# A change to a kernel

A Trainium2 kernel in Tile. Each change is traced through the code before it is run; then its result is given, and at the end why.

## The inputs

From the reference program:

~~~python
D_MODEL = 1024
BATCH = 1
SEQ = 128
DEPTH = 1
DEC_BATCH = 1
DEC_SEQ = 1024
PAST_LEN = 128
GRID_W = 64
HEAD_SIZE = 64
D_RWKV = D_MODEL // 2
N_HEADS_RWKV = D_RWKV // HEAD_SIZE
D_CONV = D_MODEL // 2
CONV_WIDTH = 3
LORA_DECAY = 64
LORA_ICLR = 64
D_FF = 2816
N_DIR = 2
N_MOD = 9
N_NORMS = 6
EPS_RMS = 1e-6
EPS_GN = 64e-5
HALF_STEP = 0.5
D_IN = 4 * D_RWKV + 3 * D_CONV + 2 * D_MODEL
kernel_name = "bidir_rwkv7_shortconv_macaron_prefix_dit_step"
_first_inputs = setup_inputs
_narrow_inputs = setup_inputs
~~~

The reference program's inputs, by name, type and shape:

~~~text
x_prompt: float32 [1, 128, 1024]
x_sample: float32 [1, 1024, 1024]
c: float32 [1, 1024]
state_rwkv: float32 [1, 1, 2, 8, 64, 64]
c_ctx: float32 [1024]
w_mod: float32 [1, 1024, 9216]
b_mod: float32 [1, 9216]
norm_g: float32 [1, 6, 1024]
ffn1_w13: float32 [1, 1024, 5632]
ffn1_w2: float32 [1, 2816, 1024]
ffn2_w13: float32 [1, 1024, 5632]
ffn2_w2: float32 [1, 2816, 1024]
w_in: float32 [1, 1024, 5632]
mu_shift: float32 [1, 2, 2, 1024]
decay_w0: float32 [1, 2, 512]
decay_w1: float32 [1, 2, 1024, 64]
decay_w2: float32 [1, 2, 64, 512]
iclr_a0: float32 [1, 2, 512]
iclr_a1: float32 [1, 2, 1024, 64]
iclr_a2: float32 [1, 2, 64, 512]
k_k: float32 [1, 512]
k_a: float32 [1, 512]
r_k: float32 [1, 8, 64]
gn_gain: float32 [1, 512]
gn_bias: float32 [1, 512]
conv_w: float32 [1, 3, 512]
conv_b: float32 [1, 512]
w_branch_a: float32 [1, 512, 1024]
w_branch_b: float32 [1, 512, 1024]
w_out: float32 [1, 1024, 1024]
~~~

## The kernel

This version passes the check below. Parts that the changes do not touch are left out, as marked.

~~~python
from contextlib import ExitStack
import numpy as np
import concourse.bass as bass
import concourse.tile as tile
from concourse import mybir
from concourse._compat import with_exitstack
F32 = mybir.dt.float32
F32R = mybir.dt.float32r
I32 = mybir.dt.int32
AF = mybir.ActivationFunctionType
ALU = mybir.AluOpType
AX = mybir.AxisListType
PSUM = bass.MemoryType.PSUM
DRAM = bass.MemoryType.DRAM
D = 1024
NCTX = 128
NLAT = 1024
T = NCTX + NLAT
FF = 2816
CDEC = float(np.exp(-0.5))
NT = 3
TW = T // NT
LEAD = 3000
SEGS = [[(0, 128, 0), (128, 384, 1)], [(0, 384, 1)], [(0, 384, 1)]]
C_ID, C_BO, C_MF, C_MB, C_SM, C_SEL, C_ONE, C_E, C_N = 0, 128, 256, 384, 512, 772, 774, 776, 856
# ... lines 26 to 49 left out
def body(ctx: ExitStack, tc: tile.TileContext, I: dict, y_prompt, y_sample, new_state):
    nc = tc.nc
    V, G, S, PE, SP = nc.vector, nc.gpsimd, nc.scalar, nc.tensor, nc.sync
    def pool(stack, name, bufs=1, space=None):
        kw = {} if space is None else {"space": space}
        return stack.enter_context(tc.tile_pool(name=name, bufs=bufs, **kw))
    per = pool(ctx, "per")
# ... lines 57 to 66 left out
        return psp.tile([128, TW], F32, name=name, tag=tag, bufs=1 if tag in ("yy", "oc") else 2)
# ... lines 68 to 71 left out
    ident = cst[:, C_ID:C_ID + 128]
    bones = cst[:, C_BO:C_BO + 128]
    masks = [cst[:, C_MF:C_MF + 128], cst[:, C_MB:C_MB + 128]]
# ... lines 75 to 92 left out
    rkvd = [[dram.tile([128, T], F32, name=f"rkvd{i}_{p}") for p in range(4)] for i in range(3)]
    thd_ = [[[dram.tile([128, T], F32, name=f"thd{d}{i}{p}") for p in range(4)] for i in range(2)] for d in range(2)]
    kkd = [dram.tile([128, T], F32, name=f"kkd{p}") for p in range(4)]
# ... lines 96 to 106 left out
        S.activation(out=hi, in_=src, func=AF.Copy)
        V.tensor_tensor(out=lo, in0=src, in1=hi.bitcast(F32), op=ALU.subtract)
    def load_w(src, nk):
        out = []
        with tc.high_priority(offset=LEAD):
            for k0 in range(0, nk, 4):
                n = min(4, nk - k0)
                st = wp["st"].tile([128, 4, 128], F32, name="wst", tag="wst")
# ... lines 115 to 132 left out
        V.tensor_scalar(out=h, in0=x, scalar1=-0.5, scalar2=None, op0=ALU.mult)
        V.tensor_scalar(out=y.bitcast(I32), in0=x.bitcast(I32), scalar1=1, scalar2=None, op0=ALU.arith_shift_right)
        V.tensor_scalar(out=y.bitcast(I32), in0=y.bitcast(I32), scalar1=-1, scalar2=0x5F3759DF, op0=ALU.mult, op1=ALU.add)
# ... lines 136 to 142 left out
        V.tensor_scalar(out=x, in0=ps[:, :n], scalar1=scale, scalar2=eps, op0=ALU.mult, op1=ALU.add)
        return newton(x, n)
    def compact(sq, n, rhs, nr, scale, eps, tag="sc"):
        ps = psp.tile([128, 16], F32, name="cps", tag=tag, bufs=1 if tag == "oc" else 2)
# ... lines 147 to 150 left out
        ps = psp.tile([128, TW], F32, name="bcps", tag="sc")
# ... lines 152 to 154 left out
        S.activation(out=bc, in_=ps, func=AF.Copy)
# ... lines 156 to 171 left out
    def sq_acc(ssum, src, first, tag="t", eng=G):
# ... lines 173 to 195 left out
    def mod_direct(mp, hc):
        ps = psp.tile([128, 512], F32, name="mps", tag="sq")
        for k0 in range(0, 8, 2):
            st = mp.tile([128, 2, 512], F32, name="wmod", tag="wmod")
# ... lines 200 to 202 left out
        row = mp.tile([2, 512], F32, name="mrow", tag="mst", bufs=3)
        S.activation(out=row, in_=ps[0:2], func=AF.Copy)
        ps = psp.tile([128, 4, 2], F32, name="mpt", tag="sq")
# ... lines 206 to 209 left out
        V.tensor_tensor(out=mod[:, j0:j0 + n], in0=ps, in1=BM[:, j0:j0 + n].unsqueeze(2).to_broadcast([128, n, 2]), op=ALU.add)
    def mod_half(mp, hc):
        acc = [mp.tile([128, 512], F32, name=f"macc{c}", tag=f"macc{c}", bufs=1) for c in range(2)]
        for k in range(8):
            st = mp.tile([128, 512], F32, name="wmod", tag="mst", bufs=3)
# ... lines 215 to 231 left out
    def mod_pre(name, n, jscale):
        t_ = per.tile([128, 8, 2], F32, name="g_" + name)
        V.scalar_tensor_tensor(out=t_, in0=chunk_(jscale), scalar=1.0, in1=ng(n), op0=ALU.add, op1=ALU.mult)
        return t_
    def mod_post(name, n, jgate, f):
        t_ = per.tile([128, 8, 2], F32, name="p_" + name)
        V.scalar_tensor_tensor(out=t_, in0=chunk_(jgate), scalar=f, in1=ng(n), op0=ALU.mult, op1=ALU.mult)
        return t_
    GROUPS = [3] * 6 + [4]
    def ffn(ap_, op_, sp, w13, w2, lead, between, done, each=None):
# ... lines 242 to 244 left out
        for gi, gn in enumerate(GROUPS):
            first, last = gi == 0, gi == len(GROUPS) - 1
            A = {}
# ... lines 248 to 288 left out
    with ExitStack() as ph:
        op_ = pool(ph, "outp", 1)
        sp = pool(ph, "sp", 1)
        with ExitStack() as p0:
            xr_p = pool(p0, "xr", 2)
            mdp = pool(p0, "md", 4)
            X = [[op_.tile([128, TW], F32, name=f"x{k}_{t}", tag=f"o{k}_{t}") for t in range(NT)] for k in range(8)]
            rows = xr_p.tile([16, 128], F32, name="rows0", tag="crow")
# ... lines 297 to 306 left out
            PE.transpose(ps[:, 0:120], rows1[0:120], ident[0:120, 0:120])
            V.tensor_copy(par[:, 0:120], ps[:, 0:120])
            rows = xr_p.tile([128, 128], F32, name="rows2", tag="xrow2", bufs=1)
            r0 = 0
            for nm, pat, n in (("decay_w0", "d (p q) -> (d p) q", 8), ("iclr_a0", "d (p q) -> (d p) q", 8), ("k_k", "(p q) -> p q", 4),
# ... lines 312 to 314 left out
                a = a.rearrange("(p h) q -> p (h q)", h=2) if pat is None else a.rearrange(pat, q=128)
                G.dma_start(rows[r0:r0 + n], a)
                r0 += n
            def x_third(t):
                xs = sp.tile([128, 16], F32, name="xs", tag="xs", bufs=3)
                for i in range(3 * t, 3 * t + 3):
                    xr = xr_p.tile([128, D], F32, name="xr", tag="xr", bufs=3)
                    SP.dma_start(xr, I["x_prompt"][0] if i == 0 else I["x_sample"][0, (i - 1) * 128:i * 128])
                    for hf in range(2):
                        junk = psp.tile([128, 512], F32, name="xsq", tag="yy", bufs=1)
                        S.activation(out=junk, in_=xr[:, hf * 512:(hf + 1) * 512], func=AF.Square, accum_out=xs[:, 8 * hf + i - 3 * t:8 * hf + i - 3 * t + 1])
                    off = (i % 3) * 128
                    for hf in range(2):
                        ps = psp.tile([128, 4, 128], F32, name="ptx", tag="mm")
                        for k in range(4):
                            PE.transpose(ps[:, k], xr[:, (hf * 4 + k) * 128:(hf * 4 + k + 1) * 128], ident)
                        for k in range(4):
                            if k % 2:
                                V.tensor_copy(X[hf * 4 + k][t][:, off:off + 128], ps[:, k])
                            else:
                                S.activation(out=X[hf * 4 + k][t][:, off:off + 128], in_=ps[:, k], func=AF.Copy)
                V.tensor_tensor(out=xs[:, 0:3], in0=xs[:, 0:3], in1=xs[:, 8:11], op=ALU.add)
                V.tensor_scalar(out=xs[:, 0:3], in0=xs[:, 0:3], scalar1=1.0 / D, scalar2=1e-6, op0=ALU.mult, op1=ALU.add)
# ... lines 338 to 345 left out
            prenorm(0, [X[k][0] for k in range(8)], bcs[0], g0, chunk_(0))
            for t in (1, 2):
                rs0 = x_third(t)
                prenorm(t, [X[k][t] for k in range(8)], bcast(rs0, sp), g0, chunk_(0))
            ps = psp.tile([128, 128], F32, name="pr2", tag="sc")
            PE.transpose(ps[:, 0:r0], rows[0:r0], ident[0:r0, 0:r0])
            V.tensor_copy(par[:, 128:128 + r0], ps[:, 0:r0])
            for k in range(8):
                for t in range(NT):
                    SP.dma_start(xd[k][t], X[k][t])
# ... lines 356 to 371 left out
    with ExitStack() as ph:
# ... lines 373 to 377 left out
        def rows_of(name, tag, src, k, eng):
            ps = psp.tile([128, 3, 128], F32, name="pfl", tag="sc")
            for i in range(3):
                PE.transpose(ps[:, i], src[:, i * 128:(i + 1) * 128], ident)
            dst = hp.tile([128, 3, 128], F32, name=name, tag=f"{tag}{k}_0")
            if eng is S:
                S.activation(out=dst, in_=ps, func=AF.Copy)
            else:
                V.tensor_copy(dst, ps)
            return dst
        def between(f):
            if f == 1:
                env["p5"] = mod_post("5", 5, 8, 0.5)
        xt, ot = [], []
        def each(m, o):
            a = tmp("of")
            for lo, hi, c in SEGS[2]:
                S.activation(out=a[:, lo:hi], in_=o[:, lo:hi], func=AF.Copy, scale=env["p5"][:, m, c:c + 1])
            ot.append(rows_of("ot", "hl", a, m, V))
# ... lines 397 to 406 stand in the diff
                    x = tmp("xf")
                    SP.dma_start(x, xd[k][2])
                    xt.append(rows_of("xt", "hh", x, k, S))
            postnorm(t, O, ss, env["p5"], False, False, xpool, sp)
            for i in range(3):
                tt = 3 * t + i
                orow = sp.tile([128, D], F32, name="orow", tag="orow", bufs=2)
                for hf in range(2):
                    ps = psp.tile([128, 4, 128], F32, name="pto", tag="sc")
                    for k in range(4):
                        PE.transpose(ps[:, k], O[hf * 4 + k][t][:, i * 128:(i + 1) * 128], ident)
                    S.activation(out=orow[:, hf * 512:(hf + 1) * 512], in_=ps.rearrange("p a b -> p (a b)"), func=AF.Copy)
                SP.dma_start(y_prompt[0] if tt == 0 else y_sample[0, (tt - 1) * 128:tt * 128], orow)
        ffn(ap_, op_, sp, I["ffn2_w13"][0], I["ffn2_w2"][0], [(0, 1), (2,)], between, done, each)
def mixer(nc, tc, pool, env):
    class E:
        pass
    e = E()
    e.__dict__.update(env)
    V, G, S, PE, SP, I = e.V, e.G, e.S, e.PE, e.SP, e.I
    split, load_w, dense, hx, newton, compact = e.split, e.load_w, e.dense, e.hx, e.newton, e.compact
    ident, bones, masks, smask, sel, ones, per = e.ident, e.bones, e.masks, e.smask, e.sel, e.ones, e.per
    unit = e.unit
    rkvd, thd_, kkd, bvd, gd, gad, gbd, yad, cbvd, xd = e.rkvd, e.thd_, e.kkd, e.bvd, e.gd, e.gad, e.gbd, e.yad, e.cbvd, e.xd
    hh, hl = e.hh, e.hl
    dram = e.dram
    def small(name, n):
        return per.tile([128, n], F32, name=name)
    hw0, ha0 = small("hw0", 8), small("ha0", 8)
    V.tensor_scalar(out=hw0, in0=e.W0, scalar1=0.5, scalar2=None, op0=ALU.mult)
    V.tensor_scalar(out=ha0, in0=e.A0, scalar1=0.5, scalar2=None, op0=ALU.mult)
    c1, c0, c02 = small("c1", 4), small("c0", 4), small("c02", 4)
# ... lines 439 to 444 stand in the diff
    cw2, cb2 = small("cw2", 12), small("cb2", 4)
    V.tensor_scalar(out=cw2, in0=e.CW_, scalar1=0.5, scalar2=None, op0=ALU.mult)
    V.tensor_scalar(out=cb2, in0=e.CB_, scalar1=0.5, scalar2=None, op0=ALU.mult)
    w_in = I["w_in"][0]
    NI = 18
    nd = [dram.tile([2, 16, 1024], F32, name=f"nd{i}") for i in range(NI)]
    xdd = [dram.tile([2, 16, 1024], F32, name=f"xdd{i}") for i in range(NI)]
    with ExitStack() as ph:
        st = pool(ph, "scan_static")
        sc = pool(ph, "scan", 1)
        s2 = pool(ph, "scan2", 2)
        q2 = pool(ph, "q2", 2)
        q1 = pool(ph, "q1", 1)
        ps_, tmp = e.psp, e.tmp
        SG = st.tile([128, 4, 65], F32, name="sg")
# ... lines 460 to 469 stand in the diff
            cnt[key] += 1
            return lst[(cnt[key] - 1) % len(lst)]
        def proj(col, evac, ts=range(NT)):
            w = load_w(w_in[:, col:col + 128], 8)
            for t in ts:
                ps = ps_.tile([128, TW], F32, name="pj", tag="mm")
                dense(ps, w, 8, hx(t))
                evac(t, ps)
        def to_dram(dst, func=AF.Copy, mk=None, **kw):
            def f(t, ps):
                o = mk() if mk else tmp("fso", tag="s")
                S.activation(out=o, in_=ps, func=func, **kw)
                SP.dma_start(dst[:, t * TW:(t + 1) * TW], o)
            return f
        def job_rkv(p, parts=(range(NT),)):
            for ts in parts:
                for i in range(3):
                    proj(i * 512 + p * 128, to_dram(rkvd[i][p]), ts)
        def job_g(p):
            proj(1536 + p * 128, to_dram(gd[p], AF.Tanh, scale=0.5))
        def job_gate(m):
            proj(3584 + m * 128, to_dram(gad[m], AF.Tanh, scale=0.5))
            proj(3584 + 1024 + m * 128, to_dram(gbd[m], AF.Tanh, scale=0.5))
        def job_conv(j):
            u_ = {}
            def ev_cc(t, ps):
                u_[t] = tmp("ccs")
                S.activation(out=u_[t], in_=ps, func=AF.Copy)
            def ev_xc(t, ps):
# ... lines 499 to 501 left out
                S.activation(out=c, in_=u, func=AF.Identity, scale=cw2[:, 4 + j:5 + j], bias=cb2[:, j:j + 1])
                segs = [(0, 1, 128), (128, 4, 64)] if t == 0 else [(0, 6, 64)]
                for o, n, w_ in segs:
                    uu = u[:, o:o + n * w_].rearrange("p (n w) -> p n w", w=w_)
                    cc = c[:, o:o + n * w_].rearrange("p (n w) -> p n w", w=w_)
                    V.scalar_tensor_tensor(out=cc[:, :, 1:], in0=uu[:, :, :w_ - 1], scalar=cw2[:, j:j + 1], in1=cc[:, :, 1:], op0=ALU.mult, op1=ALU.add)
                    V.scalar_tensor_tensor(out=cc[:, :, :w_ - 1], in0=uu[:, :, 1:], scalar=cw2[:, 8 + j:9 + j], in1=cc[:, :, :w_ - 1], op0=ALU.mult, op1=ALU.add)
                u_[t] = c
            def ev_cb(t, ps):
                o = tmp("fso", tag="s")
                V.tensor_tensor(out=o, in0=u_[t], in1=ps, op=ALU.mult)
                SP.dma_start(cbvd[j][:, t * TW:(t + 1) * TW], o)
# ... lines 514 to 516 left out
        def job_lora(d):
            w = s2.tile([128, 8, 128], F32, name="lw", tag="AB0")
            SP.dma_start(w[:, :, 0:64], I["decay_w1"][0, d].rearrange("(k p) m -> p k m", p=128))
            SP.dma_start(w[:, :, 64:128], I["iclr_a1"][0, d].rearrange("(k p) m -> p k m", p=128))
            wb32 = s2.tile([128, 8, 128], F32, name="lwb", tag="AB0")
            for i in range(2):
                mu = e.MU_[:, (d * 2 + i) * 8:(d * 2 + i + 1) * 8].unsqueeze(2).to_broadcast([128, 8, 64])
                V.tensor_tensor(out=wb32[:, :, i * 64:(i + 1) * 64], in0=w[:, :, i * 64:(i + 1) * 64], in1=mu, op=ALU.mult)
            wa32 = s2.tile([128, 8, 128], F32, name="lwa", tag="AB1")
            V.tensor_tensor(out=wa32, in0=w, in1=wb32, op=ALU.subtract)
            def parts(src, p0, t0, p1, t1):
                hi, lo = (p0.tile([128, 8, 128], F32R, name="lph", tag=t0), p1.tile([128, 8, 128], F32R, name="lpl", tag=t1))
                split(hi, lo, src)
                return [(hi[:, k], lo[:, k]) for k in range(8)]
            wa = parts(wa32, s2, "S0", s2, "S0")
            wb = parts(wb32, s2, "S1", s2, "S1")
            w2s = s2.tile([128, 8, 128], F32, name="lw2", tag="AB1")
            G.memset(w2s, 0.0)
            SP.dma_start(w2s[0:64, 0:4], I["decay_w2"][0, d].rearrange("r (k m) -> r k m", m=128))
            SP.dma_start(w2s[64:128, 4:8], I["iclr_a2"][0, d].rearrange("r (k m) -> r k m", m=128))
            w2 = parts(w2s, sc, "un", sc, "lm")
            zs = YL
            for t in range(NT):
                ps = ps_.tile([128, TW], F32, name="lz", tag="sc")
                dense(ps, wb, 8, hx(t))
                S.activation(out=zs[:, t * TW:(t + 1) * TW], in_=ps, func=AF.Copy)
            for t in range(NT):
                ps = ps_.tile([128, TW], F32, name="lz", tag="sc")
                dense(ps, wa, 8, hx(t))
                z = tmp("lzs")
                S.activation(out=z, in_=ps, func=AF.Copy)
                for o0, s0, n in shifted(t, d):
                    V.tensor_tensor(out=z[:, o0:o0 + n], in0=z[:, o0:o0 + n], in1=zs[:, s0:s0 + n], op=ALU.add)
# ... lines 550 to 553 left out
                for i in range(2):
                    for p in range(4):
                        ps2 = ps_.tile([128, TW], F32, name="lo2", tag="sq")
                        dense(ps2, [w2[i * 4 + p]], 1, [(zh, zl)])
                        to_dram(thd_[d][i][p], AF.Tanh, mk=lambda: q2.tile([128, 512], F32, name="lfo", tag="bk")[:, :TW], scale=0.5, bias=(hw0, ha0)[i][:, d * 4 + p:d * 4 + p + 1])(t, ps2)
        def shifted(t, d):
            out = []
            for s0, s1 in ((0, NCTX), (NCTX, T)):
                a, b = max(t * TW, s0), min((t + 1) * TW, s1)
                if a >= b:
                    continue
                if d == 0:
                    a = max(a, s0 + 1)
                else:
                    b = min(b, s1 - 1)
                out.append((a - t * TW, a - 1 if d == 0 else a + 1, b - a))
            return out
        def bload(src, t0, n, tag):
            a = q2.tile([128, 256], F32, name=tag, tag=tag)[:, :n]
            SP.dma_start(a, src[:, t0:t0 + n])
            return a
        def stage_a(p, t0, n, zv, z0):
            nt, nb = n // 128, n // 64
            r = oload(rkvd[0][p], t0, n, "or")
            k = oload(rkvd[1][p], t0, n, "ok")
            v = q1.tile([128, 320], F32, name="lv", tag="lv")
            if t0 == 0:
                SP.dma_start(v[:, 0:64], rkvd[2][p][:, 0:64])
                SP.dma_start(v[:, 64:64 + n], rkvd[2][p][:, 0:n])
            else:
                SP.dma_start(v[:, 0:64 + n], rkvd[2][p][:, t0 - 64:t0 + n])
            ti0 = oload(thd_[0][1][p], t0, n, "od")
            ti1 = oload(thd_[1][1][p], t0, n, "oi")
            a = q1.tile([128, 256], F32, name="sa", tag="o1")[:, :n]
            S.activation(out=a, in_=k, func=AF.Square, scale=e.KK_[:, p:p + 1])
            rs = compact(a, nt, sel, 2, 1.0, 1e-12, "oc")
            rb = q1.tile([128, 2, 2, 64], F32, name="rb", tag="o2")
            V.tensor_copy(rb[:, :nt], rs.rearrange("p (i h) -> p i h", h=2).unsqueeze(3).to_broadcast([128, nt, 2, 64]))
            ps = ps_.tile([128, 256], F32, name="kkb", tag="oc", bufs=1)[:, :n]
            for i in range(nt):
                PE.transpose(ps[:, i * 128:(i + 1) * 128], rb[:, i].rearrange("p h k -> p (h k)"), ident)
            kk = q1.tile([128, 256], F32, name="kkn", tag="o3")[:, :n]
            V.scalar_tensor_tensor(out=kk, in0=k, scalar=e.KK_[:, p:p + 1], in1=ps, op0=ALU.mult, op1=ALU.mult)
# ... lines 597 to 604 stand in the diff
            G.tensor_tensor(out=b, in0=b, in1=k, op=ALU.mult)
            V.scalar_tensor_tensor(out=b, in0=r, scalar=rk4[:, p:p + 1], in1=b, op0=ALU.mult, op1=ALU.mult)
            ps = ps_.tile([128, 256], F32, name="bon", tag="oc", bufs=1)[:, :n]
            PE.matmul(ps, bones, b, start=True, stop=True)
            o = q1.tile([128, 256], F32, name="bvo", tag="o1")[:, :n]
            V.tensor_tensor(out=o, in0=v[:, 64:64 + n], in1=ps, op=ALU.mult)
            S.activation(out=o, in_=o, func=AF.Identity, bias=gb4[:, p:p + 1])
            SP.dma_start(bvd[p][:, t0:t0 + n], o)
        def oload(src, t0, n, tag):
            a = q1.tile([128, 256], F32, name=tag, tag=tag)[:, :n]
            SP.dma_start(a, src[:, t0:t0 + n])
            return a
        def zblock(p, b):
            return ZV[b + 1] if b in (1, 2) else ZV[(p % 2) * 4 + (b == 3)]
        def prepare(p, b):
            stage_a(p, NCTX + b * 256, 256, zblock(p, b), 0)
        def operands(p, d, b, A, it):
            stage_b(p, d, NCTX + b * 256, 256, A, 0, it)
        def stage_b(p, d, t0, n, A, s0, it):
# ... lines 624 to 632 stand in the diff
            L = q1.tile([128, 4, 65], F32, name="fl", tag="fl")[:, :nb]
            fl = "p s t -> p (s t)"
            V.tensor_tensor_scan(out=L.rearrange(fl), data0=smask[:, :nb * 65], data1=sg.rearrange(fl), initial=0.0, op0=ALU.mult, op1=ALU.add)
            Fd = q1.tile([128, 4, 65], F32, name="ff", tag="ff")[:, :nb]
            Gd = q1.tile([128, 4, 65], F32, name="gg", tag="gg")[:, :nb]
            S.activation(out=Fd, in_=L, func=AF.Exp, scale=-CDEC)
            S.activation(out=Gd, in_=L, func=AF.Exp, scale=CDEC)
            if d == 0:
# ... lines 641 to 672 stand in the diff
            ps = t_.ap[0][0]
            return bass.AP(tensor=t_.tensor, offset=t_.offset + r * ps, ap=[[4 * ps, 32], [1, n]])
        def solve(A, it):
            un = sc.tile([128, 1152], F32, name="un", tag="un")
            for r in range(4):
                (SP, S)[r % 2].dma_start(lanes(un, r, 1024), nd[it].rearrange("d u x -> (d u) x"))
            Lm = sc.tile([128, 1024], F32, name="lm", tag="lm")
            V.tensor_copy(Lm[0:64].rearrange("p (i j) -> p j i", j=32), un[0:64, 0:1024].rearrange("p (a b) -> p a b", b=32))
            S.activation(out=Lm[64:128], in_=un[64:128, 0:1024], func=AF.Copy)
            V.memset(ap_(Lm, 0, [(33, 32)]), 1.0)
            X8 = sc.tile([128, 320], F32, name="x8", tag="x8")
            S.activation(out=X8.rearrange("p (b x) -> p b x", b=4), in_=unit.unsqueeze(1).to_broadcast([128, 4, 80]), func=AF.Copy)
            RR = sc.tile([128, 48], F32, name="rr", tag="rr")
            def dot(out, a, b, dims):
                n = int(np.prod(dims))
                pv = ap_(un, 0, [(n // int(np.prod(dims[:k + 1])), dims[k]) for k in range(3)])
                V.tensor_tensor(out=pv, in0=a, in1=b, op=ALU.mult)
                V.tensor_reduce(out=out, in_=pv, axis=AX.X, op=ALU.add)
            for m in range(1, 8):
                dot(ap_(X8, m, [(80, 4), (8, 10)]), ap_(Lm, 32 * m, [(264, 4), (0, 10), (1, m + 1)]), ap_(X8, 0, [(80, 4), (8, 10), (1, m + 1)]), (4, 10, m + 1))
            V.tensor_copy(ap_(YS, 0, [(72, 4), (32, 2), (1, 8)]), ap_(X8, 64, [(80, 4), (8, 2), (1, 8)]))
            for B in range(1, 4):
                n, w = 2 * B, 8 * B
                dot(ap_(RR, 0, [(8, n), (1, 8)]), ap_(Lm, 32 * w, [(0, n), (32, 8), (1, w)]), ap_(YS, 0, [(32, n), (0, 8), (1, w)]), (n, 8, w))
                dot(ap_(YS, w, [(32, n), (1, 8)]), ap_(X8, 80 * B, [(0, n), (1, 8), (8, 8)]), ap_(RR, 0, [(8, n), (0, 8), (1, 8)]), (n, 8, 8))
# ... lines 698 to 784 stand in the diff
            tg = oload(gd[p], t0, n, "ok")
            ps = ps_.tile([128, 256], F32, name="gm", tag="oc", bufs=1)[:, :n]
            PE.matmul(ps, bones, y, start=True, stop=True)
            yc = q1.tile([128, 256], F32, name="yc_", tag="o1")[:, :n]
            V.scalar_tensor_tensor(out=yc, in0=ps, scalar=-1.0 / 64, in1=y, op0=ALU.mult, op1=ALU.add)
            a = q1.tile([128, 256], F32, name="ysq", tag="o2")[:, :n]
            S.activation(out=a, in_=yc, func=AF.Square)
            rs = compact(a, nt, sel, 2, 1.0 / 64, 64e-5, "oc")
            rb = q1.tile([128, 2, 2, 64], F32, name="rb2", tag="o3")
            V.tensor_copy(rb[:, :nt], rs.rearrange("p (i h) -> p i h", h=2).unsqueeze(3).to_broadcast([128, nt, 2, 64]))
            ps = ps_.tile([128, 256], F32, name="gv", tag="oc", bufs=1)[:, :n]
            for i in range(nt):
                PE.transpose(ps[:, i * 128:(i + 1) * 128], rb[:, i].rearrange("p h k -> p (h k)"), ident)
            V.tensor_tensor(out=yc, in0=yc, in1=ps, op=ALU.mult)
            V.scalar_tensor_tensor(out=yc, in0=yc, scalar=gg4[:, p:p + 1], in1=bv, op0=ALU.mult, op1=ALU.add)
            o = q1.tile([128, 256], F32, name="yo", tag="o4")[:, :n]
            V.scalar_tensor_tensor(out=o, in0=tg, scalar=1.0, in1=yc, op0=ALU.add, op1=ALU.mult)
            SP.dma_start(yad[p][:, t0:t0 + n], o)
# ... lines 803 to 836 stand in the diff
                        c = i if d == 0 else 1 - i
# ... lines 838 to 852 stand in the diff
            job_lora(0)
            job_lora(1)
        items = [(p, q) for p in range(4) for q in range(4)] + [(4, 0), (4, 1)]
        fill = {0: [(job_rkv, 1), (job_g, 0)], 1: [(job_rkv, 2), (job_conv, 0)], 2: [(job_rkv, 3), (job_g, 1)],
                3: [(job_g, 2), (job_conv, 1)], 4: [(job_g, 3), (job_conv, 2)], 5: [(job_conv, 3), (job_gate, 0)],
                6: [(job_gate, 1)], 7: [(job_gate, 2)], 8: [(job_gate, 3)], 9: [(job_gate, 4)]}
        late = (5, 6, 7)
        A = {}
        def front(i):
            p, q = items[i]
            A[i] = item_bufs()
            if p < 4:
                operands(p, 0, q, A[i], i)
                operands(p, 1, 3 - q, A[i], i)
            else:
                for pp in range(2):
                    for d in range(2):
                        stage_b(2 * q + pp, d, 0, 128, A[i], 2 * pp, i)
        def ahead(i):
# ... lines 872 to 874 left out
            if p == 4:
                for pp in range(2):
                    stage_a(2 * q + pp, 0, 128, ZV[q], 2 * pp)
            elif q == 0:
                prepare(p, 0)
                prepare(p, 3)
            elif q == 1:
# ... lines 882 to 889 left out
        with chain():
            front(0)
            solve(A[0], 0)
        with beside():
            ahead(1)
        for i, (p, q) in enumerate(items):
            with chain():
                if i + 1 < NI:
                    front(i + 1)
                if p < 4:
                    seq_latent(p, q, A[i], A.get(i + 1) if q < 3 else None)
                else:
                    seq_ctx(q, A[i])
                if i + 1 < NI:
                    solve(A[i + 1], i + 1)
            with beside():
                ahead(i + 2)
                if p == 4:
                    for pp in range(2):
                        finish(2 * q + pp, 0, 128, YL[:, (2 * q + pp) * 128:(2 * q + pp + 1) * 128])
                else:
                    for b in {2: (1, 2), 3: (0, 3)}.get(q, ()):
                        finish(p, NCTX + b * 256, 256, YL[:, b * 256:(b + 1) * 256])
            for f, a in fill.get(i, ()):
                f(a)
    with ExitStack() as ph:
# ... lines 916 to 919 left out
        for nm, src in (("a", yad), ("b", cbvd)):
            for k in range(4):
                for t in range(NT):
                    x = tmp("brl")
                    SP.dma_start(x, src[k][:, t * TW:(t + 1) * TW])
# ... lines 925 to 931 left out
        for m in range(8):
            wa = load_w(I["w_branch_a"][0, :, m * 128:(m + 1) * 128], 4)
            wb = load_w(I["w_branch_b"][0, :, m * 128:(m + 1) * 128], 4)
            for t in range(NT):
# ... lines 936 to 940 left out
                SP.dma_start(ta, gad[m][:, t * TW:(t + 1) * TW])
                tb = tmp("tb", tag="s")
                SP.dma_start(tb, gbd[m][:, t * TW:(t + 1) * TW])
                V.scalar_tensor_tensor(out=ta, in0=ta, scalar=1.0, in1=pa, op0=ALU.add, op1=ALU.mult)
# ... lines 945 to 985 left out
~~~

## The check

Each version is built for the chip and then run in the instruction-level simulator with its race detector on. The run must end, and the outputs must be finite and agree with the reference within bounds. A version can fail by a data race, a semaphore race, a deadlock, NaN or inf, wrong values, a read of memory that it has not written, or a refusal by the build. The simulator fills memory that was never written with NaN and refuses most reads of bytes that still belong to an earlier tile. Tile gives a tile its slot at its first write; tiles of one tag take their slots in the order in which the code first writes them, while other ready work may be reordered; a deadlock over slots is found when the kernel is built.

## Change 1, to the kernel above

~~~diff
--- before.py
+++ after.py
@@ -397,10 +397,15 @@
         def done(t, O, ss):
             if t == 2:
                 rs = compact(ss, 3, ones, 1, 1.0 / D, 1e-6)
-                for k in range(8):
+                for k in (5, 0, 6, 1, 2, 7, 3, 4):
                     for i in range(3):
-                        V.scalar_tensor_tensor(out=ot[k][:, i], in0=ot[k][:, i], scalar=rs[:, i:i + 1], in1=xt[k][:, i], op0=ALU.mult, op1=ALU.add)
-                    (SP, S)[k % 2].dma_start(y_sample[0, 640:1024, k * 128:(k + 1) * 128].rearrange("(i p) m -> p i m", p=128), ot[k])
+                        if k < 5:
+                            V.scalar_tensor_tensor(out=ot[k][:, i], in0=ot[k][:, i], scalar=rs[:, i:i + 1], in1=xt[k][:, i], op0=ALU.mult, op1=ALU.add)
+                        else:
+                            S.activation(out=ot[k][:, i], in_=ot[k][:, i], func=AF.Copy, scale=rs[:, i:i + 1])
+                    if k >= 5:
+                        G.tensor_tensor(out=ot[k], in0=ot[k], in1=xt[k], op=ALU.add)
+                    SP.dma_start(y_sample[0, 640:1024, k * 128:(k + 1) * 128].rearrange("(i p) m -> p i m", p=128), ot[k])
                 return
             if t == 0:
                 for k in range(8):
@@ -439,6 +444,13 @@
     V.tensor_scalar(out=c1, in0=e.KA_, scalar1=0.5, scalar2=None, op0=ALU.mult)
     V.tensor_scalar(out=c0, in0=e.KA_, scalar1=-0.5, scalar2=1.0, op0=ALU.mult, op1=ALU.add)
     V.tensor_scalar(out=c02, in0=c0, scalar1=2.0, scalar2=None, op0=ALU.mult)
+    fa2, fb2 = ([small(f"{n}{x}", 4) for x in range(2)] for n in ("fa", "fb"))
+    for x in range(2):
+        V.memset(fa2[x], -0.5)
+        V.memset(fb2[x], -0.5)
+        kr = slice(64 - 64 * x, 128 - 64 * x)
+        V.tensor_copy(fa2[x][kr], c1[kr])
+        V.tensor_copy(fb2[x][kr], c0[kr])
     rk4, gg4, gb4 = small("rk4", 4), small("gg4", 4), small("gb4", 4)
     for dst, src in ((rk4, e.RK_), (gg4, e.GG_), (gb4, e.GB_)):
         V.tensor_scalar(out=dst, in0=src, scalar1=0.25, scalar2=None, op0=ALU.mult)
@@ -460,10 +472,9 @@
         YS = st.tile([128, 256], F32, name="ys")
         YL = st.tile([128, T], F32, name="yl")
         ZV = [st.tile([128, 4, 128], F32, name=f"zv{i}") for i in range(6)]
-        RZ = [st.tile([128, 128], F32, name=f"rz{i}") for i in range(2)]
         UB = [st.tile([128, 128], F32, name=f"ub{i}") for i in range(5)]
         G.memset(SG[:, :, 0:1], 0.0)
-        for t_ in ZV + RZ + UB + [YS]:
+        for t_ in UB + [YS]:
             G.memset(t_, 0.0)
         cnt = {"u": 0}
         def rot(lst, key):
@@ -597,8 +608,11 @@
             SP.dma_start(kkd[p][:, t0:t0 + n], kk)
             ps = ps_.tile([128, 4, 128], F32, name="vt", tag="oc", bufs=1)
             for i in range(nb):
-                PE.transpose(ps[:, i], v[:, i * 64:i * 64 + 128], ident)
-            S.activation(out=zv[64:128, z0:z0 + nb], in_=ps[64:128, 0:nb], func=AF.Copy)
+                PE.transpose(ps[:, i, 0:64], v[0:64, i * 64:i * 64 + 128], ident[0:64, 0:64])
+                PE.transpose(ps[0:64, i, 64:128], v[64:128, i * 64 + 64:i * 64 + 128], ident[64:128, 64:128])
+            for h in range(2):
+                kr, hc = slice(64 - 64 * h, 128 - 64 * h), slice(64 * h, 64 * h + 64)
+                S.activation(out=zv[kr, z0:z0 + nb, hc], in_=ps[kr, 0:nb, hc], func=AF.Copy)
             b = q1.tile([128, 256], F32, name="sb", tag="o4")[:, :n]
             G.tensor_tensor(out=b, in0=ti0, in1=ti1, op=ALU.add)
             V.tensor_scalar(out=b, in0=b, scalar1=c1[:, p:p + 1], scalar2=c02[:, p:p + 1], op0=ALU.mult, op1=ALU.add)
@@ -624,9 +638,12 @@
             nb = n // 64
             td = bload(thd_[d][0][p], t0, n, "ld")
             r = bload(rkvd[0][p], t0, n, "lr")
-            k = bload(rkvd[1][p], t0, n, "lk")
             ti = bload(thd_[d][1][p], t0, n, "li")
-            kk = bload(kkd[p], t0, n, "lkk")
+            kw = q2.tile([128, 2, 256], F32, name="lkw", tag="lkw")[:, :, :n]
+            for h in range(2):
+                hr = slice(64 * h, 64 * h + 64)
+                SP.dma_start(kw[hr, h], kkd[p][hr, t0:t0 + n])
+                SP.dma_start(kw[hr, 1 - h], rkvd[1][p][hr, t0:t0 + n])
             c3 = "p (s t) -> p s t"
             sg = SG[:, :nb]
             V.tensor_scalar(out=sg[:, :, 1:65], in0=td.rearrange(c3, t=64), scalar1=0.5, scalar2=0.5, op0=ALU.mult, op1=ALU.add)
@@ -641,32 +658,36 @@
                 fa, fr, fb = Fd[:, :, 0:64], Fd[:, :, 1:65], Gd[:, :, 1:65]
             else:
                 fa, fr, fb = Gd[:, :, 1:65], Gd[:, :, 0:64], Fd[:, :, 0:64]
-            AR, BT, FT, Sb = A["AR"][d], A["BT"][d], A["FT"][d], A["S"][d]
-            G.tensor_copy(FT[:, s0:s0 + nb], Fd[:, :, 64])
-            V.tensor_tensor(out=AR[:, s0:s0 + nb, 0:64], in0=kk.rearrange(c3, t=64), in1=fa, op=ALU.mult)
-            V.tensor_tensor(out=AR[:, s0:s0 + nb, 64:128], in0=r.rearrange(c3, t=64), in1=fr, op=ALU.mult)
-            BK = q2.tile([128, 4, 128], F32, name="bk", tag="bk")[:, :nb]
-            a = q1.tile([128, 256], F32, name="kka", tag="kka")[:, :n]
-            V.scalar_tensor_tensor(out=a, in0=ti, scalar=1.0, in1=kk, op0=ALU.add, op1=ALU.mult)
-            V.scalar_tensor_tensor(out=BK[:, :, 0:64], in0=a.rearrange(c3, t=64), scalar=-0.5, in1=fb, op0=ALU.mult, op1=ALU.mult)
-            b = q1.tile([128, 256], F32, name="kd", tag="kka")[:, :n]
-            V.tensor_scalar(out=b, in0=ti, scalar1=c1[:, p:p + 1], scalar2=c0[:, p:p + 1], op0=ALU.mult, op1=ALU.add)
-            V.tensor_tensor(out=b, in0=b, in1=k, op=ALU.mult)
-            V.tensor_tensor(out=BK[:, :, 64:128], in0=b.rearrange(c3, t=64), in1=fb, op=ALU.mult)
+            E, TT, BT, FT = A["E"][d], A["T"][d], A["BT"][d], A["FT"][d]
+            S.activation(out=FT[:, s0:s0 + nb], in_=Fd[:, :, 64], func=AF.Copy)
+            BK = q2.tile([128, 4, 2, 64], F32, name="bk", tag="bk")[:, :nb]
+            X = q1.tile([128, 2, 256], F32, name="kka", tag="kka")[:, :, :n]
+            for x in range(2):
+                V.tensor_scalar(out=X[:, x], in0=ti, scalar1=fa2[x][:, p:p + 1], scalar2=fb2[x][:, p:p + 1], op0=ALU.mult, op1=ALU.add)
+            V.tensor_tensor(out=X, in0=X, in1=kw, op=ALU.mult)
+            V.tensor_tensor(out=BK, in0=X.rearrange("p x (s t) -> p s x t", t=64), in1=fb.unsqueeze(2).to_broadcast([128, nb, 2, 64]), op=ALU.mult)
+            for h in range(2):
+                hr = slice(64 * h, 64 * h + 64)
+                V.tensor_tensor(out=E[hr, s0:s0 + nb, h, 0:64], in0=kw[hr, h].rearrange(c3, t=64), in1=fa[hr], op=ALU.mult)
+                V.tensor_tensor(out=E[hr, s0:s0 + nb, h, 64:128], in0=r[hr].rearrange(c3, t=64), in1=fr[hr], op=ALU.mult)
+            mk = masks[d].unsqueeze(1).to_broadcast([128, nb, 128])
             for h in range(2):
                 ps = ps_.tile([128, 4, 128], F32, name="scr", tag="sc")
-                hr = slice(64 * h, 64 * h + 64)
+                hr, kr = slice(64 * h, 64 * h + 64), slice(64 - 64 * h, 128 - 64 * h)
                 for i in range(nb):
-                    PE.matmul(ps[:, i], BK[hr, i], AR[hr, s0 + i], start=True, stop=True)
-                V.tensor_tensor(out=Sb[:, s0:s0 + nb, h], in0=ps[:, :nb], in1=masks[d].unsqueeze(1).to_broadcast([128, nb, 128]), op=ALU.mult)
-            ndv = nd[it].rearrange("d (s h b) (i j) -> d b i (s h) j", s=4, h=2, i=32)
-            for b_ in range(2):
-                cr = slice(32 * b_, 32 * b_ + 32)
-                SP.dma_start(ndv[d, b_, :, s0 * 2:(s0 + nb) * 2], Sb[cr, s0:s0 + nb, :, cr].rearrange("p s h t -> p (s h) t"))
+                    PE.matmul(ps[:, i], BK[hr, i].rearrange("p x t -> p (x t)"), E[hr, s0 + i, h], start=True, stop=True)
+                V.tensor_tensor(out=TT[hr, s0:s0 + nb], in0=ps[hr, :nb], in1=mk[hr], op=ALU.mult)
+                V.tensor_tensor(out=E[kr, s0:s0 + nb, h], in0=ps[kr, :nb], in1=mk[kr], op=ALU.mult)
+            ndv = nd[it].rearrange("d (s h b) (i j) -> d b h i s j", s=4, h=2, i=32)
+            for h in range(2):
+                for b_ in range(2):
+                    SP.dma_start(ndv[d, b_, h, :, s0:s0 + nb], TT[quad(h, b_), s0:s0 + nb, 32 * b_:32 * b_ + 32])
             ps = ps_.tile([128, 4, 128], F32, name="bkt", tag="sc")
             for i in range(nb):
-                PE.transpose(ps[:, i], BK[:, i], ident)
+                PE.transpose(ps[:, i], BK[:, i].rearrange("p x t -> p (x t)"), ident)
             S.activation(out=BT[:, s0:s0 + nb], in_=ps[:, :nb], func=AF.Copy)
+        def quad(h, b):
+            return slice(64 * h + 32 * b, 64 * h + 32 * b + 32)
         def ap_(t_, off, dims):
             return bass.AP(tensor=t_.tensor, offset=t_.offset + off, ap=[list(t_.ap[0])] + [list(x) for x in dims])
         def lanes(t_, r, n):
@@ -698,87 +719,102 @@
             for r in range(4):
                 (SP, S)[r % 2].dma_start(xdd[it].rearrange("d u (b r x) -> (d u) b r x", b=4, r=4)[:, :, r],
                                          lanes(YS, r, 256).rearrange("p (b x) -> p b x", b=4))
-            xv = xdd[it].rearrange("d (s h b) (i j) -> d b i (s h) j", s=4, h=2, i=32)
-            S0, S1 = A["S"]
-            def blk(Sb, r, c):
-                return Sb[32 * r:32 * r + 32, :, :, 32 * c:32 * c + 32].rearrange("p s h t -> p (s h) t")
-            TB, PBs = ([un[0:64, o + 256 * d:o + 256 * d + 256].rearrange("p (u t) -> p u t", t=32) for d in range(2)] for o in (0, 512))
-            SP.dma_start(blk(S0, 0, 0), xv[0, 0])
-            S.dma_start(TB[1][32:64], xv[1, 1])
-            SP.dma_start(TB[1][0:32], xv[1, 0])
-            S.dma_start(blk(S0, 1, 1), xv[0, 1])
-            ps = ps_.tile([128, 8, 32], F32, name="trx", tag="sq")
-            for u in range(8):
-                PE.transpose(ps[0:32, u], blk(S0, 0, 0)[:, u], ident[0:32, 0:32])
-            S.activation(out=TB[0][0:32], in_=ps[0:32], func=AF.Copy)
-            for b_ in range(2):
-                cr = slice(32 * b_, 32 * b_ + 32)
-                ps = ps_.tile([128, 8, 32], F32, name="trx", tag="sq")
-                for u in range(8):
-                    PE.matmul(ps[cr, u], TB[1][cr, u], ident[cr, cr], start=True, stop=True)
-                if b_:
-                    V.tensor_copy(blk(S1, b_, b_), ps[cr])
+            xv = xdd[it].rearrange("d (s h b) (i j) -> d b h i s j", s=4, h=2, i=32)
+            T0, T1 = A["T"]
+            def blk(t_, h, r, c):
+                return t_[quad(h, r), :, 32 * c:32 * c + 32]
+            TB, PB = ([un[:, o + 128 * d:o + 128 * d + 128].rearrange("p (s t) -> p s t", t=32) for d in range(2)] for o in (0, 256))
+            PB = PB[0]
+            for h in range(2):
+                (SP, S)[h].dma_start(blk(T0, h, 0, 0), xv[0, 0, h])
+                (SP, S)[h].dma_start(TB[1][quad(h, 1)], xv[1, 1, h])
+                (SP, S)[h].dma_start(TB[1][quad(h, 0)], xv[1, 0, h])
+                (SP, S)[h].dma_start(blk(T0, h, 1, 1), xv[0, 1, h])
+            ps = ps_.tile([128, 2, 4, 32], F32, name="trx", tag="sq")
+            for s in range(4):
+                for h in range(2):
+                    q = quad(h, 0)
+                    PE.matmul(ps[q, 0, s], blk(T0, h, 0, 0)[:, s], ident[q, q], start=True, stop=True)
+            S.activation(out=TB[0][quad(0, 0)], in_=ps[quad(0, 0), 0], func=AF.Copy)
+            V.tensor_copy(TB[0][quad(1, 0)], ps[quad(1, 0), 0])
+            for s in range(4):
+                for h in range(2):
+                    for b_ in (1, 0):
+                        q = quad(h, b_)
+                        PE.matmul(ps[q, 1, s], TB[1][q, s], ident[q, q], start=True, stop=True)
+            for b_ in (0, 1):
+                S.activation(out=blk(T1, 0, b_, b_), in_=ps[quad(0, b_), 1], func=AF.Copy)
+                V.tensor_copy(blk(T1, 1, b_, b_), ps[quad(1, b_), 1])
+            ps = ps_.tile([128, 4, 32], F32, name="l64", tag="sq")
+            order = [(d, h, d, 1 - d) for d in range(2) for h in range(2)]
+            for s in range(4):
+                for d, h, b0, b1 in order:
+                    PE.matmul(ps[quad(h, b1), s], blk(A["T"][d], h, b0, b1)[:, s], TB[d][quad(h, b0), s], start=True, stop=True)
+            S.activation(out=PB, in_=ps, func=AF.Copy)
+            ps2 = ps_.tile([128, 4, 32], F32, name="l64b", tag="sq")
+            for s in range(4):
+                for d, h, b0, b1 in order:
+                    PE.matmul(ps2[quad(h, b0), s], PB[quad(h, b1), s], blk(A["T"][d], h, b1, b1)[:, s], start=True, stop=True)
+            for d, h, b0, b1 in order:
+                if h:
+                    V.tensor_copy(blk(A["T"][d], h, b0, b1), ps2[quad(h, b0)])
                 else:
-                    S.activation(out=blk(S1, b_, b_), in_=ps[cr], func=AF.Copy)
-            for d in range(2):
-                b0, b1 = (0, 1) if d == 0 else (1, 0)
-                r0, r1 = slice(32 * b0, 32 * b0 + 32), slice(32 * b1, 32 * b1 + 32)
-                Sb = A["S"][d]
-                ps = ps_.tile([128, 8, 32], F32, name="l64", tag="sq")
-                for u in range(8):
-                    PE.matmul(ps[r1, u], Sb[r0, u // 2, u % 2, r1], TB[d][r0, u], start=True, stop=True)
-                PB = PBs[d]
-                S.activation(out=PB[r1], in_=ps[r1], func=AF.Copy)
-                ps2 = ps_.tile([128, 8, 32], F32, name="l64b", tag="sq")
-                for u in range(8):
-                    PE.matmul(ps2[r0, u], PB[r1, u], Sb[r1, u // 2, u % 2, r1], start=True, stop=True)
-                V.tensor_copy(blk(Sb, b0, b1), ps2[r0])
-        def step(d, A, s, zv, zs, U, Ff, ydst, first):
-            Sb, AR, BT = A["S"][d], A["AR"][d], A["BT"][d]
-            sq = ps_.tile([128, 512], F32, name="sq", tag="sq")
-            if U is not None:
-                PE.matmul(sq[0:64, 0:128], AR[:, s, 0:64], U, start=True, stop=False)
+                    S.activation(out=blk(A["T"][d], h, b0, b1), in_=ps2[quad(h, b0)], func=AF.Copy)
+        HR = [slice(0, 64), slice(64, 128)]
+        def cell(w, s, h):
+            return w[HR[h], s, HR[h]]
+        def put(w, s):
+            return [cell(w, s, h) for h in range(2)]
+        def spare():
+            u = rot(UB, "u")
+            return [u[HR[h], HR[h]] for h in range(2)], u
+        def move(src, dst):
+            S.activation(out=dst[0], in_=src[0], func=AF.Copy)
+            V.tensor_copy(dst[1], src[1])
+        def step(d, A, s, w, U, Ff, ydst, first, dst):
+            E, TT, BT = A["E"][d], A["T"][d], A["BT"][d]
+            sq = ps_.tile([128, 192], F32, name="sq", tag="sq")
+            yp = ps_.tile([128, 64], F32, name="yp", tag="yy", bufs=1)
+            rows = [slice(0, 128)] * 2 if U else HR[::-1]
+            W = [w[:, s, HR[h]] for h in range(2)]
             for h in range(2):
-                PE.matmul(sq[0:64, 64 * h:64 * h + 64], Sb[:, s, h, 0:64], zv[:, zs, 64 * h:64 * h + 64], start=(U is None and h == 0), stop=(h == 1))
-            rz = RZ[d]
-            S.activation(out=rz[0:64], in_=sq[0:64, 0:128], func=AF.Copy)
+                PE.matmul(sq[HR[h], 0:64], E[rows[h], s, h, 0:64], W[h][rows[h]], start=True, stop=True)
+            if U and dst:
+                for h in range(2):
+                    if Ff is None:
+                        S.activation(out=dst[h], in_=W[h][HR[h]], func=AF.Copy)
+                    else:
+                        S.activation(out=dst[h], in_=W[h][HR[h]], func=AF.Copy, scale=Ff[HR[h]])
+            rz = q2.tile([128, 64], F32, name="rz", tag=f"rz{d}")
+            S.activation(out=rz, in_=sq[:, 0:64], func=AF.Copy)
             for h in range(2):
-                PE.matmul(sq[0:64, 128 + 64 * h:192 + 64 * h], Sb[:, s, h, 0:64], rz[:, 64 * h:64 * h + 64], start=(h == 0), stop=(h == 1))
-            Z = q2.tile([128, 128], F32, name="z", tag=f"z{d}")
-            G.tensor_copy(Z[64:128], zv[64:128, zs])
-            V.tensor_copy(Z[0:64], sq[0:64, 128:256])
+                PE.matmul(yp[HR[h]], W[h][rows[h]], E[rows[h], s, h, 64:128], start=True, stop=False)
             for h in range(2):
-                PE.matmul(sq[64 * h:64 * h + 64, 256:320], BT[:, s, 64 * h:64 * h + 64], Z[:, 64 * h:64 * h + 64], start=True, stop=True)
-            Un = rot(UB, "u")
-            if U is not None and Ff is not None:
-                UF = q2.tile([128, 128], F32, name="uf", tag="uf")
-                S.activation(out=UF, in_=U, func=AF.Copy, scale=Ff)
-            else:
-                UF = U
+                PE.matmul(sq[HR[h], 64:128], TT[HR[h], s, 0:64], rz[HR[h]], start=True, stop=True)
             for h in range(2):
-                hr = slice(64 * h, 64 * h + 64)
-                dl = sq[hr, 256:320]
-                if UF is None:
-                    V.tensor_scalar(out=Un[hr, hr], in0=dl, scalar1=Ff[hr], scalar2=None, op0=ALU.mult)
-                elif Ff is None:
-                    V.tensor_tensor(out=Un[hr, hr], in0=dl, in1=UF[hr, hr], op=ALU.add)
-                else:
-                    V.scalar_tensor_tensor(out=Un[hr, hr], in0=dl, scalar=Ff[hr], in1=UF[hr, hr], op0=ALU.mult, op1=ALU.add)
-            yp = ps_.tile([128, 64], F32, name="yp", tag="yy", bufs=1)
-            if U is not None:
-                PE.matmul(yp, U, AR[:, s, 64:128], start=True, stop=False)
+                V.tensor_copy(W[h][HR[h]], sq[HR[h], 64:128])
+            if dst:
+                for h in range(2):
+                    PE.matmul(sq[HR[h], 128:192], BT[:, s, HR[h]], W[h], start=True, stop=True)
+                for h in range(2):
+                    dl = sq[HR[h], 128:192]
+                    if not U:
+                        V.tensor_scalar(out=dst[h], in0=dl, scalar1=Ff[HR[h]], scalar2=None, op0=ALU.mult)
+                    elif Ff is None:
+                        V.tensor_tensor(out=dst[h], in0=dl, in1=dst[h], op=ALU.add)
+                    else:
+                        V.scalar_tensor_tensor(out=dst[h], in0=dl, scalar=Ff[HR[h]], in1=dst[h], op0=ALU.mult, op1=ALU.add)
             for h in range(2):
-                PE.matmul(yp[64 * h:64 * h + 64], Z[:, 64 * h:64 * h + 64], Sb[:, s, h, 64:128], start=(U is None), stop=True)
+                PE.matmul(yp[HR[h]], W[h][HR[h]], TT[HR[h], s, 64:128], start=False, stop=True)
             if first:
                 S.activation(out=ydst, in_=yp, func=AF.Copy)
             else:
                 V.tensor_tensor(out=ydst, in0=ydst, in1=yp, op=ALU.add)
-            return Un
         def item_bufs():
             ab = [s2.tile([128, 2, 4, 128], F32, name=f"ab{d}", tag=f"AB{d}") for d in range(2)]
-            return {"AR": [t_[:, 0] for t_ in ab], "BT": [t_[:, 1] for t_ in ab],
+            return {"T": [t_[:, 0] for t_ in ab], "BT": [t_[:, 1] for t_ in ab],
                     "FT": [s2.tile([128, 4], F32, name=f"ft{d}", tag=f"FT{d}") for d in range(2)],
-                    "S": [s2.tile([128, 4, 2, 128], F32, name=f"s{d}", tag=f"S{d}") for d in range(2)]}
+                    "E": [s2.tile([128, 4, 2, 128], F32, name=f"e{d}", tag=f"S{d}") for d in range(2)]}
         def finish(p, t0, n, y):
             nt = n // 128
             bv = oload(bvd[p], t0, n, "or")
@@ -803,34 +839,44 @@
         def init_state(p, A):
             stt = q1.tile([128, 2, 64], F32, name="sti", tag="sti")
             SP.dma_start(stt, I["state_rwkv"][0, 0, :, 2 * p:2 * p + 2].rearrange("d h v k -> (h v) d k"))
-            U = []
             for d in range(2):
                 ps = ps_.tile([128, 64], F32, name="u0", tag="sq")
                 for h in range(2):
-                    PE.matmul(ps[64 * h:64 * h + 64], stt[:, d], ident[:, 64 * h:64 * h + 64], start=True, stop=True)
-                u = rot(UB, "u")
+                    PE.matmul(ps[HR[h]], stt[:, d], ident[:, HR[h]], start=True, stop=True)
+                u = put(zblock(p, 3 * d), 3 * d)
                 for h in range(2):
-                    hr = slice(64 * h, 64 * h + 64)
                     if d == 0:
-                        V.tensor_copy(u[hr, hr], ps[hr])
+                        V.tensor_copy(u[h], ps[HR[h]])
                     else:
-                        V.tensor_scalar(out=u[hr, hr], in0=ps[hr], scalar1=A["FT"][1][hr, 3:4], scalar2=None, op0=ALU.mult)
-                U.append(u)
-            return U
+                        V.tensor_scalar(out=u[h], in0=ps[HR[h]], scalar1=A["FT"][1][HR[h], 3:4], scalar2=None, op0=ALU.mult)
         state = {}
         def seq_latent(p, q, A, nxt):
+            blocks = [zblock(p, q), zblock(p, 3 - q)]
             if q == 0:
-                state["U"] = init_state(p, A)
-            U = state["U"]
+                init_state(p, A)
+            if q == 2:
+                for d in range(2):
+                    move(state[d], put(blocks[d], 3 * d))
             for i in range(4):
-                c = 4 * q + i
-                U[0] = step(0, A, i, zblock(p, q), i, U[0], A["FT"][0][:, i:i + 1], YL[:, c * 64:(c + 1) * 64], q < 2)
-                s = 3 - i
-                c = 4 * (3 - q) + s
-                Ff = A["FT"][1][:, s - 1:s] if s else (nxt["FT"][1][:, 3:4] if nxt else None)
-                U[1] = step(1, A, s, zblock(p, 3 - q), s, U[1], Ff, YL[:, c * 64:(c + 1) * 64], q < 2)
+                for d in range(2):
+                    s = (i, 3 - i)[d]
+                    b = (q, 3 - q)[d]
+                    c = 4 * b + s
+                    if d == 0:
+                        Ff = A["FT"][0][:, i:i + 1]
+                    else:
+                        Ff = A["FT"][1][:, s - 1:s] if s else (nxt["FT"][1][:, 3:4] if nxt else None)
+                    if i < 3:
+                        dst = put(blocks[d], (i + 1, s - 1)[d])
+                    elif q == 3:
+                        dst = None
+                    elif q == 1:
+                        dst = state[d] = spare()[0]
+                    else:
+                        dst = put(zblock(p, (b + 1, b - 1)[d]), 3 * d)
+                    step(d, A, s, blocks[d], True, Ff, YL[:, c * 64:(c + 1) * 64], q < 2, dst)
         def seq_ctx(q, A):
-            U = [[None, None], [None, None]]
+            U = {}
             for i in range(2):
                 for pp in range(2):
                     for d in range(2):
@@ -838,15 +884,17 @@
                         s = 2 * pp + c
                         Ff = A["FT"][0][:, s:s + 1] if d == 0 else (A["FT"][1][:, s - 1:s] if c == 1 else None)
                         y0 = (2 * q + pp) * 128 + c * 64
-                        U[pp][d] = step(d, A, s, ZV[q], s, U[pp][d], Ff, YL[:, y0:y0 + 64], i == 0)
+                        if i:
+                            move(U[pp, d][0], put(ZV[q], s))
+                        U[pp, d] = spare()
+                        step(d, A, s, ZV[q], i > 0, Ff, YL[:, y0:y0 + 64], i == 0, U[pp, d][0])
             for pp in range(2):
                 for d in range(2):
                     ps = ps_.tile([128, 128], F32, name="sf", tag="sq")
-                    PE.transpose(ps, U[pp][d], ident)
+                    PE.transpose(ps, U[pp, d][1], ident)
                     o = q1.tile([128, 64], F32, name="sfo", tag="sti")
                     for h in range(2):
-                        hr = slice(64 * h, 64 * h + 64)
-                        V.tensor_copy(o[hr], ps[hr, hr])
+                        V.tensor_copy(o[HR[h]], ps[HR[h], HR[h]])
                     SP.dma_start(e.new_state[0, 0, d, 4 * q + 2 * pp:4 * q + 2 * pp + 2].rearrange("h v k -> (h v) k"), o)
         job_rkv(0, ((0, 1), (2,)))
         with tc.high_priority(offset=20000):
~~~

### Trace

1. Hunks in order.
- `done`, t==2: k reordered; for k≥5 ScalarE scales `ot[k]`, GpSimd adds `xt[k]`; stores on SP.
- `fa2`, `fb2`: four new [128,4] tiles of `per`.
- `RZ` removed; `ZV` leaves the memset list.
- `stage_a`: two transposes per i into `vt` (tag oc), from `v[0:64]` and `v[64:128]`; `zv` gets off-diagonal blocks only.
- `stage_b`: `kw` (tag lkw) replaces `k`, `kk`; new `X`, `BK`, `E`, `TT`; `nd` written per `quad`.
- `solve` tail: `trx`, `l64`, `l64b` (tag sq) written by quadrant.
- `step`: state held in diagonal cells of `zv`; `sq` [128,192], `yp`, `rz`.
- `item_bufs`, `init_state`, `seq_latent`, `seq_ctx`: `put`, `spare`, `move`.

2. `done`. Both paths give ot·rs + xt. GpSimd's operands are SBUF tiles of `hp`; `rs` is already used as a pointer scalar. The order lists 0..7 once each.

3. `fa2`/`fb2`. x=0 has `kr`=64:128, x=1 has 0:64. `kw[hr, h]` holds kk and `kw[hr, 1-h]` holds k, so slot 0 is kk on partitions 0:64 and k on 64:128. On kk rows X = (−0.5·ti −0.5)·kk, the old (ti+1)·kk·(−0.5). On k rows X = (c1·ti+c0)·k, the old `b`. `BK` columns are [b|k] for head 0 and [k|b] for head 1.

4. `stage_a` indices, n=256, nb=4. First transpose: `v[0:64, i*64:i*64+128]`, out [128,64]; partitions 64:128 hold block i of head 0. Second: `v[64:128, i*64+64:i*64+128]`, out partitions 0:64, columns 64:128, block i of head 1. At i=3 the columns end at 320, the width of `v`. The copies read `ps[64:128,..,0:64]` and `ps[0:64,..,64:128]`, both written.

5. `stage_a` bank. `vt` is [128,4,128] fp32, 2048 bytes a partition, one bank. The first transpose has operands at partitions 0:64 (row tile 0) and writes quadrants 0–3. The second has operands at 64:128 (row tile 64) and writes quadrants 0,1 of the same bank. They are neighbours on TensorE, at disjoint columns, with no data dependency. The Trainium skill, page "PSUM — Partial Sum Buffer", states that different row tiles may not access one bank at once, that software must synchronise them, and that such writes into one bank × quadrant raise a collision. Tile gives two TensorE instructions queue order only, which does not cover row tiles. Are both of one tiling mode? K is 64 in both, but M is 128 and 64, so the tile sizes are 64×128 and 64×64. The measured collision is worded for one tiling mode; the Trainium skill does not say what a mode change orders. The pair is an unguarded cross-row-tile write into quadrants 0,1, repeated as 0, 64, 0, 64 over i. In the old line all transposes had K=128.

6. Scores. `E[hr,..,h]` is written before the matmul reads it. For h=0, out rows 0:64 are b-rows and go to `TT[0:64]`; rows 64:128 are k-rows and go to `E[64:128,..,0]`. For h=1 the halves swap, matching `hr`/`kr`. All bytes of `E` and `TT` are written. Each h has its own `scr` tile, and two live tiles never share a bank, so row tiles 0 and 64 do not write one bank while both tiles are live. The mask: formerly b-rows always met `masks` rows 0:64; head 1's b-rows now meet rows 64:128. That is equal only if the two row halves agree on the columns used. The old use (both halves strict on a-columns, inclusive on r-columns) suggests so, but the constant's lines are left out.

7. `solve`, quadrants. First group: row tile q, output q, for quadrants 0 and 2. Second group, per s: 1, 0, 3, 2. Each quadrant is written only from its own row tile. `l64` order (d,h,b0,b1): (0,0,0,1) row 0→quadrant 1; (0,1,0,1) row 64→3; (1,0,1,0) row 32→0; (1,1,1,0) row 96→2. `l64b` is the mirror. Different row tiles share a bank but never a quadrant; the same PSUM page reports different quadrants of one bank running clean for engine pairs, while its row-tile quote speaks of the whole bank. The old `trx` loop took a new tile per `b_`, which this version gives up. `PB` is shared by both d on disjoint quadrants, all four written. `TB` lies in `un[:,0:256]`, `PB` in 256:384. Tile position 96 is allowed by the page "TensorE: Matmul & The Clock Gate", which also notes a quadrant-3 XBUS fault, so a refusal is possible.

8. `step` with U true. `sq[HR[h],0:64]` is written with K=128 at row tile 0. `rz` copies it, and `sq[HR[h],64:128]` from row tile 64h waits on `rz`, which orders it. `W[h][HR[h]]` is then overwritten with z, and `sq[..,128:192]` waits on that copy. `BT` rows for head 1 are [k;b] and `W[1]` is [v;z]: consistent. `yp[HR[h]]` opens with `start=True` at K=128 and closes from row tile 64h after the z copy, which follows the first `yp` matmul's read of `W`. `yp` is alone in its bank and the heads use separate quadrants, so the written-bits hold. The state is copied to `dst` before z replaces it.

9. `step` with U false (context, i=0). `rows`=HR[::-1]: head 0 uses row tile 64 into partitions 0:64, later writes come from row tile 0. They are chained through `rz` and the z copy. The unwritten diagonal cell is not read until z is in it.

10. Diagonal cells without the memset. q=0: `init_state` fills block 0 cell 0 and block 3 cell 3. i<3 fills the next cell. q=0,i=3: d=0 writes block 1 cell 0, d=1 block 2 cell 3. q=1,i=3 goes to `spare`; q=2 moves it to block 2 cell 0 and block 1 cell 3. q=2,i=3 writes block 3 cell 0 and block 0 cell 3. Every cell is written before its read. `stage_a` no longer touches diagonals. Spares: two per p, five buffers; `seq_ctx` takes eight, the fifth reusing none still live (four live, moved before the next `spare`). `UB` keeps its memset for the full transpose.

11. Space. lkw 2×2 KiB replaces lk, lkk; kka grows 1 KiB; z0, z1, uf (3 KiB) and `RZ` (1 KiB) go, rz adds 1 KiB. No growth.

12. Weighing. Values and initialisation close. The open fault is step 5: adjacent transposes from row tiles 0 and 64 into quadrants 0,1 of one bank, with queue order only. `prepare(0,0)` meets it before any `solve` or `step`. It is issued on every schedule; only the differing tile sizes leave doubt. The shared banks of step 7 rank second, a refusal at position 96 third. The forecast is a PSUM bank conflict in `vt`.

Verdict before the run: it fails with a data race (chance of passing: 36 in 100).

### Result

The version failed with a data race.

~~~text
PsumBankConflict: PSUM bank conflict (core 0): PE WRITE(vt_10324) and the earlier PE WRITE(vt_10324) both use PSUM bank 7, partitions 0-31, and nothing orders them: the earlier instruction is PE instruction #5199 and engine PE is only synchronized with PE instructions through #5193. PSUM collision: two Tensor Engine matmuls from different row tiles (stationary operands at SBUF partitions 0 and 64, tiling mode 64x128) write the same PSUM bank quadrant (partitions 0-127 and 0-63) without ordering. The PE array runs different row tiles of one tiling mode concurrently; on trn2 this is NRT error 1004 (PSUM_COLLISION) at 4 or more fp32 columns per matmul and silently wrong sums at 1-2 columns.
Prior Instruction I-10325 :  PE Matmult wait:S[DVE_49]>=1160 out=[dt.float32@vt_10324_set:[[512, 128], [1, 64]]] in=[dt.float32@cst_81_set:[[856, 64], [1, 64]], dt.float32@lv_10288_set:[[320, 64], [1, 128]]] start_tensor_calc=True stop_tensor_calc=True is_transpose=True tile_size=(64, 128) tile_position=(0, 0) 
Current Instruction I-10326 :  PE Matmult out=[dt.float32@vt_10324_set+64:[[512, 64], [1, 64]]] in=[dt.float32@cst_81_set+54848:[[856, 64], [1, 64]], dt.float32@lv_10288_set+20544:[[320, 64], [1, 64]]] start_tensor_calc=True stop_tensor_calc=True is_transpose=True tile_size=(64, 64) tile_position=(64, 0) 
~~~

## Trying a fix

Step 5 found this: I-10325 (row tile 0, partitions 0-127) and I-10326 (row tile 64, 0-63) share `vt` without ordering. Both need K=128. In `step` with U false, `yp` has the same slip: opening and closing matmuls use different row tiles, and the z copy overwrites nothing the opener reads.

~~~diff
--- before.py
+++ after.py
@@ -609,6 +609,6 @@
             ps = ps_.tile([128, 4, 128], F32, name="vt", tag="oc", bufs=1)
             for i in range(nb):
-                PE.transpose(ps[:, i, 0:64], v[0:64, i * 64:i * 64 + 128], ident[0:64, 0:64])
-                PE.transpose(ps[0:64, i, 64:128], v[64:128, i * 64 + 64:i * 64 + 128], ident[64:128, 64:128])
+                PE.matmul(ps[:, i, 0:64], v[:, i * 64:i * 64 + 128], ident[:, 0:64], start=True, stop=True)
+                PE.matmul(ps[0:64, i, 64:128], v[:, i * 64 + 64:i * 64 + 128], ident[:, 64:128], start=True, stop=True)
             for h in range(2):
                 kr, hc = slice(64 - 64 * h, 128 - 64 * h), slice(64 * h, 64 * h + 64)
@@ -776,5 +776,5 @@
             sq = ps_.tile([128, 192], F32, name="sq", tag="sq")
             yp = ps_.tile([128, 64], F32, name="yp", tag="yy", bufs=1)
-            rows = [slice(0, 128)] * 2 if U else HR[::-1]
+            rows = [slice(0, 128)] * 2
             W = [w[:, s, HR[h]] for h in range(2)]
             for h in range(2):
@@ -887,4 +887,7 @@
                         if i:
                             move(U[pp, d][0], put(ZV[q], s))
+                        else:
+                            for z_ in put(ZV[q], s):
+                                V.memset(z_, 0.0)
                         U[pp, d] = spare()
                         step(d, A, s, ZV[q], i > 0, Ff, YL[:, y0:y0 + 64], i == 0, U[pp, d][0])
~~~

Both `vt` matmuls now use all 128 rows, so queue order suffices; the identity's column half selects the same values into the same cells. With zeroed diagonal cells the context `yp` opener reads all of `W[h]`, so the z copy must wait for it and the closing matmul for the copy. No tile is added. The remaining risk is a fault hidden behind the first, in `solve`, the mask halves or the state cells. Chance of passing: 76 in 100.

The patched version passed the check.

The run confirms that the message's fault in `vt` is gone; the patched version was not run on a chip. The patch cures it. The `yp` edit, sound by the code, was not tested alone. That `yp` has "the same slip" is false in the order of the code: the closing matmul waits for the z copy, and the z copy waits for the second `sq` matmul, which the code issues after the opener. Given up: half-height reads in `stage_a` and the state-free context opening, now zeroed cells. "Both need K=128" is false: separate banks would serve too. Left as it was: `solve` writes one bank from different row tiles, in different quadrants.

## Why change 1 failed

The rule comes from the message and the Trainium skill, page "PSUM — Partial Sum Buffer": different row tiles of one tiling mode writing one bank × quadrant need synchronising, and disjoint columns do not help. Before the change one full-height transpose per block read all partitions, so there was one row tile.

A chip would likely be harmed: the transposes are far wider than the columns at which the error appears. The page words its measurement for one tiling mode, and the tile sizes here are 64×128 and 64×64.

The trace in hindsight. Step 5 decided it, with the right pair, bank and quadrants.

The message settles step 5's doubt over tile sizes for the checker only: it puts these two transposes, with tile sizes 64×128 and 64×64, in one mode, 64×128. The patch leaves step 7's shared banks and tile position 96 in `solve` as they were, and the patched version passed with them; no quadrant there is written from two row tiles. That page's vendor quote still forbids the shared bank without naming quadrants.

Step 9's chain orders `sq` by data. For `yp` with U false it rests on queue order: the z copy does not wait on the first `yp` matmul for its own sake, since that matmul reads the other half of `W[h]`. It waits on the second `sq` matmul, which the code issues later, and matmuls complete in program order. The order that Tile gave the two matmuls is not printed, and no run reported this pair.

Step 6's mask equality rested on left-out lines; the patch does not touch it, and the patched version matches the reference. Step 12's claim that `prepare(0,0)` comes first also rested on left-out lines.

To carry over. When a full-height matmul or transpose is split into pieces whose operands start at different partitions, list the PSUM bank and 32-partition quadrants each piece writes. Two row tiles of one tiling mode writing one bank × quadrant with no wait between them can collide, even at disjoint columns.
